# A change to a kernel

A Trainium2 kernel in Tile for eight cores. Each change is traced through the code before it is run; then its result is given, and at the end why.

## The inputs

From the reference program:

~~~python
D_MODEL = 1024
BATCH = 1
SEQ = 256
DEPTH = 4
HEAD_DIM = 64
N_HEADS = D_MODEL // HEAD_DIM
D_FF = 2816
NORM_EPS = 1e-6
N_MIXERS = 3
REL_BUCKETS = 32
REL_MAX_DIST = 1024
QBLK = 128
A_KV_HEADS = 2
A_WINDOW = 128
B_KV_GROUPS = 4
CMP_LEN = 32
CMP_STRIDE = 16
CMP_HIDDEN = 256
SLC_BLK = 64
SLC_TOPK = 16
B_WINDOW = 512
B_QCHUNK = 128
MOBA_BLK = 256
MOBA_TOPK = 3
MOBA_QCHUNK = 64
NEG = -1e30
TINY = 1e-30
A_IN = N_HEADS * HEAD_DIM + 2 * A_KV_HEADS * HEAD_DIM
B_IN = N_HEADS * HEAD_DIM + 6 * B_KV_GROUPS * HEAD_DIM + 3 * N_HEADS
C_IN = 3 * N_HEADS * HEAD_DIM
N_A_LAYERS = (DEPTH + 2) // 3
N_B_LAYERS = (DEPTH + 1) // 3
N_C_LAYERS = DEPTH // 3
kernel_name = "hybrid_swa_nsa_moba_macaron"
_drawn_inputs = setup_float32
def setup_float32(seed: int = 0) -> dict:
    key = jax.random.key(0)
    ks = jax.random.split(key, 16)
    f32 = jnp.float32
    hd = N_HEADS * HEAD_DIM
    def nrm(k, shape, fan_in):
        return jax.random.normal(k, shape, f32) * fan_in ** -0.5
    return {
        "x": jax.random.normal(ks[0], (BATCH, SEQ, D_MODEL), f32),
        "rel_bias": 0.5 * jax.random.normal(ks[1], (REL_BUCKETS, N_HEADS), f32),
        "norm_g": 1.0 + 0.05 * jax.random.normal(ks[2], (DEPTH, 6, D_MODEL), f32),
        "ffn_w_in": nrm(ks[3], (DEPTH, 2, D_MODEL, 2 * D_FF), D_MODEL),
        "ffn_w_out": nrm(ks[4], (DEPTH, 2, D_FF, D_MODEL), D_FF),
        "a_w_in": nrm(ks[5], (N_A_LAYERS, D_MODEL, A_IN), D_MODEL),
        "a_w_out": nrm(ks[6], (N_A_LAYERS, hd, D_MODEL), hd),
        "a_sinks": jax.random.normal(ks[7], (N_A_LAYERS, N_HEADS), f32),
        "b_w_in": nrm(ks[8], (N_B_LAYERS, D_MODEL, B_IN), D_MODEL),
        "b_w_out": nrm(ks[9], (N_B_LAYERS, hd, D_MODEL), hd),
        "b_cmp_pos": 0.5 * jax.random.normal(ks[10], (N_B_LAYERS, 2, CMP_LEN, HEAD_DIM), f32),
        "b_cmp_w1": nrm(ks[11], (N_B_LAYERS, 2, CMP_LEN * HEAD_DIM, CMP_HIDDEN), CMP_LEN * HEAD_DIM),
        "b_cmp_w2": nrm(ks[12], (N_B_LAYERS, 2, CMP_HIDDEN, HEAD_DIM), CMP_HIDDEN),
        "c_w_in": nrm(ks[13], (N_C_LAYERS, D_MODEL, C_IN), D_MODEL),
        "c_w_out": nrm(ks[14], (N_C_LAYERS, hd, D_MODEL), hd),
    }
def setup_float32(seed=0):
    import zlib
    import numpy as np
    out = dict(_drawn_inputs(seed))
    spreads = {}
    factors = {}
    for name, (base, spread) in spreads.items():
        noise = np.random.default_rng([zlib.crc32(name.encode()), seed]).standard_normal(out[name].shape)
        drawn = base * np.exp(spread * noise) if base else spread * noise
        out[name] = __import__('jax').numpy.asarray(drawn.astype(out[name].dtype))
    for name, factor in factors.items():
        out[name] = (out[name] * factor).astype(out[name].dtype)
    return out
def setup_inputs():
    return {k: jnp.asarray(v).astype(jnp.bfloat16) for k, v in setup_float32(0).items()}
~~~

## The kernel

This version passes the check below. Parts that the changes do not touch are left out, as marked.

~~~python
import numpy as np
import ml_dtypes
import concourse.bass as bass
import concourse.tile as tile
from concourse import mybir
BF = mybir.dt.bfloat16
F32 = mybir.dt.float32
I32 = mybir.dt.int32
ACT = mybir.ActivationFunctionType
ALU = mybir.AluOpType
AX = mybir.AxisListType
GROUPS = [list(range(8))]
NEG = -1e30
CLAMP = -1e29
EPS = 1e-6
D = 1024
FF = 2816
FC = FF // 8
DEPTH = 4
MAGIC = 1597163007.0
RC0, RC1, RC2 = 1.91755947, -1.33602820, 0.418452658
BUCKET_STARTS = [(i, i) for i in range(17)] + [
    (21, 17), (27, 18), (35, 19), (46, 20), (59, 21), (77, 22), (99, 23),
    (128, 24), (166, 25), (216, 26),
]
def input_shard_spec():
    return {}
def _bucket_of(dist):
    b = 0
    for start, bucket in BUCKET_STARTS:
        if dist >= start:
            b = bucket
    return b
def _constants():
    ident = np.eye(128, dtype=np.float32)
    flip = np.eye(128, dtype=np.float32)[::-1].copy()
    onehot = np.zeros((128, 768), dtype=np.float32)
    for variant, window in ((0, 128), (1, 512)):
        for n in range(383):
            dist = n - 127
            col = variant * 384 + n
            if dist < 0 or dist >= window:
                onehot[32, col] = NEG
            else:
                onehot[_bucket_of(dist), col] = 1.0
    cmp_mask = np.zeros((128, 64), dtype=np.float32)
    for half in range(2):
        for hd in range(2):
# ... lines 49 to 53 left out
            cmp_mask[:, c + (7 if half == 0 else 15):c + 16] = CLAMP
    eps = np.zeros((128, 128), dtype=np.float32)
    eps[0] = float(np.float32(EPS).astype(ml_dtypes.bfloat16))
    eps[1] = EPS - eps[0]
    ones = np.ones((128, 16), dtype=np.float32)
    return np.concatenate([ident, flip, onehot, cmp_mask, eps, ones], axis=1)
def interleave(*streams):
    live = []
    for n, g in enumerate(streams):
        if g is not None:
            t = next(g, None)
            if t is not None:
                live.append([t, n, g])
    while live:
        first = min(live, key=lambda e: (e[0], e[1]))
        t = next(first[2], None)
        if t is None:
            live.remove(first)
        else:
            first[0] = max(t, first[0])
def stretched(stream, a, b):
    for t in stream:
        yield a * t + b
def merged(*streams):
    live = []
    for n, g in enumerate(streams):
        t = next(g, None)
        if t is not None:
            live.append([t, n, g])
    while live:
        first = min(live, key=lambda e: (e[0], e[1]))
        yield first[0]
        t = next(first[2], None)
        if t is None:
            live.remove(first)
        else:
            first[0] = max(t, first[0])
class _Kernel:
    def __init__(self, tc, ins, out):
        self.tc, self.nc, self.ins, self.out = tc, tc.nc, ins, out
        self.loaded = {}
        self.queue = []
        self.credit = 0
    def sync_dep(self, later, earlier):
        self.tc.add_manual_dep(
            later.ins,
            earlier.ins.name,
            mybir.DependencyInfo(mybir.DependencyClass.Sync, mybir.DependencyReason.DATA),
            reason="paced load",
        )
    def plan_weights(self):
        ins, pid, W = self.ins, self.pid, self.wpool
        def ffn(i, w):
            t_in = W.tile([128, 8, 2, FC], BF, name="w_in", tag="w_in", bufs=4)
            t_out = W.tile([128, 3, D], BF, name="w_out", tag="w_out", bufs=4)
            src = ins["ffn_w_in"][i, w].rearrange("(k p) (u f) -> p k u f", p=128, u=2)
            srco = ins["ffn_w_out"][i, w]
            jobs = []
            for k in range(0, 8, 4):
                for u in range(2):
                    jobs.append((t_in[:, k:k + 4, u], src[:, k:k + 4, u, bass.ds(pid * FC, FC)], 368))
            for t in range(3):
                m = min(128, FC - t * 128)
                jobs.append((t_out[0:m, t, :], srco[bass.ds(pid * FC + t * 128, m), :], m * D // 512))
            return (t_in, t_out), jobs
        def wo(name, j):
            t = W.tile([128, D], BF, name="w_mix_out", tag="w_mix_out", bufs=2)
            return t, [(t[:], ins[name][j, bass.ds(pid * 128, 128), :], 264)]
        def cols(t, c0, src, start, n):
            return (t[:, :, c0:c0 + n], src[:, :, bass.ds(start, n)], max(n * 4, 40))
        def mix_a(j):
            t = W.tile([128, 8, 320], BF, name="w_mix", tag="w_mix", bufs=2)
            src = ins["a_w_in"][j].rearrange("(k p) f -> p k f", p=128)
            g = self.nc.s_assert_within(pid >> 2, 0, 1) * 64
            jobs = [
                cols(t, 0, src, pid * 128, 128),
                cols(t, 128, src, g + 1024, 64),
                cols(t, 256, src, g + 1152, 64),
            ]
            o, more = wo("a_w_out", j)
            return (t, o), jobs + more
        def mix_b():
            t = W.tile([128, 8, 776], BF, name="w_mix", tag="w_mix", bufs=2)
            src = ins["b_w_in"][0].rearrange("(k p) f -> p k f", p=128)
            g = self.nc.s_assert_within(pid >> 1, 0, 3) * 64
            jobs = [cols(t, 0, src, pid * 128, 128)]
            for c, idx in ((128, 0), (256, 1), (384, 2), (512, 4), (640, 3), (704, 5)):
                jobs.append(cols(t, c, src, g + 1024 + idx * 256, 64))
            jobs.append(cols(t, 768, src, pid * 6 + 2560, 6))
            o, more = wo("b_w_out", 0)
            return (t, o), jobs + more
        def cmp():
            jobs = []
            w1 = W.tile([128, 2, 16, 256], BF, name="w_cmp1", tag="w_cmp1", bufs=1)
            w2 = W.tile([128, 2, 2, 2, 64], BF, name="w_cmp2", tag="w_cmp2", bufs=1)
            for kv in range(2):
                s1 = ins["b_cmp_w1"][0, kv].rearrange("(i p) c -> p i c", p=128)
                for q in range(2):
                    jobs.append((w1[:, kv, q * 8:q * 8 + 8, :], s1[:, q * 8:q * 8 + 8, :], 528))
                s2 = ins["b_cmp_w2"][0, kv].rearrange("(h p) c -> p h c", p=128)
                for dup in range(2):
                    jobs.append((w2[:, kv, :, dup, :], s2, 64))
            return (w1, w2), jobs
        def mix_c():
            t = W.tile([128, 8, 384], BF, name="w_mix", tag="w_mix", bufs=2)
            src = ins["c_w_in"][0].rearrange("(k p) f -> p k f", p=128)
            jobs = [cols(t, u * 128, src, pid * 128 + u * 1024, 128) for u in range(3)]
            o, more = wo("c_w_out", 0)
            return (t, o), jobs + more
# ... lines 163 to 172 left out
    def next_job(self):
        while not self.queue:
            if self.next_group >= len(self.order):
                return None
            key, make = self.order[self.next_group]
            self.next_group += 1
            tiles, jobs = make()
            self.loaded[key] = tiles
            self.queue = [(key, job) for job in jobs]
        return self.queue.pop(0)
    def pump(self, budget, after=None):
        budget += self.credit
        while budget > 0:
            job = self.next_job()
            if job is None:
                return
            key, (dst, src, size) = job
            d = self.nc.sync.dma_start(out=dst, in_=src)
            if after is not None:
                self.sync_dep(d, after)
            budget -= size
        self.credit = budget
    def weights(self, key):
        while key not in self.loaded or any(k == key for k, _ in self.queue):
            self.pump(1 - self.credit)
        return self.loaded[key]
    def sem(self):
        s = self.cc.sems[self.sem_i]
        self.sem_i += 1
        return s
    def all_gather(self, half, src):
        g = self.hbuf[half]
        sem = self.sem()
        inc = self.cc.remote_dma_broadcast_einops(
            g[:], src, remote_sem=sem, repeat="R p f -> S p R f")
        self.cc.wait_inc(sem, inc, acquire=[g[:]])
        return g
    def hk(self, half, k):
        return self.hbuf[half][:].rearrange("p r (k t) -> p r k t", k=8)[:, :, k, :]
    def gain(self, tbl, i, j):
        c = (i * 6 + j) * 8
        return tbl[:, c:c + 8].unsqueeze(2).broadcast_to([128, 8, 16])
    def rsqrt_ops(self, v, times):
        S = self.small
        eng = self.nc.vector
        yield times[0]
        y = S.tile([128, 16], F32, name="y0")
        eng.tensor_scalar(y[:].bitcast(I32), v.bitcast(I32), -0.5, MAGIC, ALU.mult, ALU.add)
        self.yq = (y, None)
        yield times[1]
        a = S.tile([128, 16], F32, name="na")
        eng.tensor_tensor(a[:], y[:], y[:], ALU.mult)
        yield times[2]
        w = S.tile([128, 16], F32, name="nw")
        eng.tensor_tensor(w[:], a[:], v, ALU.mult)
        yield times[3]
        p = S.tile([128, 16], F32, name="np")
        eng.tensor_scalar(p[:], w[:], RC2, RC1, ALU.mult, ALU.add)
        yield times[4]
        q = S.tile([128, 16], F32, name="nq")
        eng.tensor_tensor(q[:], p[:], w[:], ALU.mult)
        self.yq = (y, q)
    def mean_square(self, sq, eps, scale, v=None):
        nc = self.nc
        if v is None:
            v = self.psum.tile([128, 16], F32, name="ps_ms", tag="py", bufs=1)[:]
        nc.tensor.matmul(v, eps, scale, start=True, stop=False, skip_group_check=True)
        for k in range(8):
            nc.tensor.matmul(v, self.mean1[:], sq[:, k, :], start=False, stop=(k == 7), skip_group_check=True)
        return v
    def raw_gather(self, half, i, j):
        hg = self.small.tile([128, 8, 16], BF, name="hg")
        self.nc.vector.tensor_tensor(hg[:], self.x[half][:], self.gain(self.gains, i, j), ALU.mult)
        self.all_gather(half, hg[:].rearrange("p k t -> p (k t)"))
    def scale_ops(self, half, sq, t_ms, times):
        nc, S = self.nc, self.small
        yield t_ms
        ms = self.mean_square(sq, self.eps_rows, self.one_cols)
        yield from self.rsqrt_ops(ms, times)
        y, q = self.yq
        yield times[5]
        r = S.tile([128, 16], F32, name="rown")
        last = nc.vector.scalar_tensor_tensor(r[:], q[:], RC0, y[:], ALU.add, ALU.mult)
        v = S.tile([128, 16], F32, name="vsb")
        nc.vector.tensor_copy(v[:], ms)
        self.v2[half] = v
        self.scale_gather(half, r)
        self.pump(self.slot_bytes, after=last)
    def scale_gather(self, half, r):
        dst = self.rall[half]
        sem = self.sem()
        inc = self.cc.remote_dma_broadcast_einops(dst[:], r[:], remote_sem=sem, repeat="R p f -> S p R f")
        self.cc.wait_inc(sem, inc, acquire=[dst[:]])
    def rb(self, half, m):
        return self.rall[half][0:m].rearrange("p r t -> p (r t)")
    def tail(self, half, i, j, ffn, nxt):
        nc, S = self.nc, self.small
        yield 1.05
        both = self.psum.tile([128, 9, 16], F32, name="ps_y", tag="py", bufs=1)
        ps, ms = both[:, 0:8], both[:, 8]
        for b in range(2):
            for s in range(8):
                nc.tensor.matmul(ps[:, 4 * b:4 * b + 4].rearrange("p k t -> p (k t)"), self.ident[:],
                                 self.recv[half][b][:, s, :], start=(b == 0 and s == 0), stop=(s == 7),
                                 skip_group_check=True)
        yield 1.8
        sq = S.tile([128, 8, 16], BF, name="sqy")
        nc.scalar.activation(sq[:], ps, ACT.Square)
        last = nxt is None
        if not last:
            ygg = S.tile([128, 8, 16], F32, name="ygg")
            nc.vector.tensor_tensor(ygg[:], ps, self.gain(self.pairs_h if ffn else self.pairs, i, j), ALU.mult)
        yield 2.12
        if ffn:
            v = self.mean_square(sq, self.eps4[:], self.v2[half][:], ms)
        else:
            v = self.mean_square(sq, self.eps_rows, self.one_cols, ms)
        yield 2.45
        yg = S.tile([128, 8, 16], F32, name="yg")
        nc.vector.tensor_tensor(yg[:], ps, self.gain(self.gains_h if ffn else self.gains, i, j), ALU.mult)
        u = S.tile([128, 8, 16], F32, name="nu")
        ug = S.tile([128, 8, 16], F32, name="nug")
        for now in self.rsqrt_ops(v, (2.65, 2.85, 3.05, 3.25, 3.5)):
            if now == 3.05:
                yield 2.9
                y0 = self.yq[0][:].unsqueeze(1).broadcast_to([128, 8, 16])
                if not last:
                    nc.gpsimd.tensor_tensor(ug[:], ygg[:], y0, ALU.mult)
                nc.gpsimd.tensor_tensor(u[:], yg[:], y0, ALU.mult)
            yield now
        q = self.yq[1][:].unsqueeze(1).broadcast_to([128, 8, 16])
        yield 3.75
        if not last:
            tg = S.tile([128, 8, 16], F32, name="tg")
            nc.vector.scalar_tensor_tensor(tg[:], q, RC0, ug[:], ALU.add, ALU.mult)
            yield 4.05
            hg = S.tile([128, 8, 16], BF, name="hg")
            nc.vector.tensor_tensor(hg[:], tg[:], self.xg[half][:], ALU.add)
            self.all_gather(half, hg[:].rearrange("p k t -> p (k t)"))
        yield 4.2
        t = S.tile([128, 8, 16], F32, name="yn")
        nc.vector.scalar_tensor_tensor(t[:], q, RC0, u[:], ALU.add, ALU.mult)
        yield 4.4
        if last:
            xb = self.work.tile([128, 8, 16], BF, name="xb")
            nc.vector.tensor_tensor(xb[:], t[:], self.x[half][:], ALU.add)
            yield 7.5
            self.finish(half, xb)
            return
        xn = self.xpool.tile([128, 8, 16], F32, name="xn", tag=f"x{half}")
        nc.vector.tensor_tensor(xn[:], t[:], self.x[half][:], ALU.add)
        self.x[half] = xn
        yield 4.6
        sq = self.squares(half)
        self.next_gained(half, *nxt)
        yield from self.scale_ops(half, sq, 5.66, (6.0, 6.15, 6.35, 6.55, 6.75, 6.95))
    def squares(self, half):
        sq = self.small.tile([128, 8, 16], BF, name="sq")
        self.nc.scalar.activation(sq[:], self.x[half][:], ACT.Square)
        return sq
    def next_gained(self, half, i, j):
        if (i * 6 + j + 2) * 8 < 192:
            xg = self.xpool.tile([128, 8, 16], F32, name="xg", tag=f"xg{half}")
            self.nc.gpsimd.tensor_tensor(xg[:], self.x[half][:], self.gain(self.gains, i, j + 2), ALU.mult)
            self.xg[half] = xg
    def project(self, half, lhs, rhs, nk, t0, t1):
        nc = self.nc
        yield t0
        banks = [self.psum.tile([128, 4, 128], F32, name="ps_c", tag="pc", bufs=2) for _ in range(2)]
        for t in range(nk):
            if t == nk - 1:
                yield t1
            for k in range(8):
                nc.tensor.matmul(banks[k // 4][:, k % 4, :], lhs(t, k), rhs(t),
                                 start=(t == 0 and k % 4 == 0), stop=(t == nk - 1),
                                 skip_group_check=True)
        ysb = []
        sem = self.sem()
        total = 0
        for b in range(2):
            yield t1 + (0.35, 0.6)[b]
            y = self.work.tile([128, 8, 4, 16], BF, name=f"ysb{b}")
# ... lines 355 to 366 left out
        self.cc.wait_inc(sem, total, acquire=[r[:] for r in self.recv[half]])
        if nk == 1:
            yield t1 + 0.6
            self.warm(5)
    def warm(self, n):
        for _ in range(n):
            self.nc.tensor.matmul(self.scratch[:], self.ident[:], self.onehot[:, 0:256], start=True, stop=True)
    def ffn(self, half, i, w):
        nc = self.nc
        w_in, w_out = self.weights(("ffn", i, w))
        aT = self.work.tile([128, 3, 128], BF, name="aT")
        def rows(t):
            return min(128, FC - t * 128)
        events = []
        mm = ((0.0, 0.5), (1.0, 2.0), (2.5, 3.0))
        silu = ((1.7, 1.9, 1.95, 2.3), (2.1, 2.3, 2.4, 2.8), (3.3, 3.4, 3.6, 3.9))
        banks = {}
        g, th, p = {}, {}, {}
        def gemm(t, u):
            m = rows(t)
            ps = self.psum.tile([128, 128], F32, name="ps_a", tag="pa", bufs=4)
            banks[t, u] = ps
            for k in range(8):
                nc.tensor.matmul(ps[0:m, :], w_in[:, k, u, t * 128:t * 128 + m], self.hk(half, k),
                                 start=(k == 0), stop=(k == 7))
        def gemms_as_loaded():
            for t in range(2):
                for u in range(2):
                    banks[t, u] = self.psum.tile([128, 128], F32, name="ps_a", tag="pa", bufs=4)
            for k in range(8):
                for (t, u), ps in banks.items():
                    nc.tensor.matmul(ps[:], w_in[:, k, u, t * 128:t * 128 + 128], self.hk(half, k),
                                     start=(k == 0), stop=(k == 7))
        def act(t, stage):
            m = rows(t)
            if stage == 0:
                g[t] = self.work.tile([128, 128], F32, name="g")
                nc.vector.tensor_tensor(g[t][0:m], banks[t, 0][0:m], self.rb(half, m), ALU.mult)
            elif stage == 1:
                th[t] = self.work.tile([128, 128], F32, name="th")
                nc.scalar.activation(th[t][0:m], g[t][0:m], ACT.Tanh, scale=0.5)
                if t < 2:
                    nc.scalar.activation(th[t][0:m], th[t][0:m], ACT.Copy, bias=1.0)
            elif stage == 2:
                p[t] = self.work.tile([128, 128], F32, name="p")
                nc.vector.tensor_tensor(p[t][0:m], g[t][0:m], banks[t, 1][0:m], ALU.mult)
            else:
                if t < 2:
                    nc.gpsimd.tensor_tensor(aT[0:m, t, :], th[t][0:m], p[t][0:m], ALU.mult)
                else:
                    nc.vector.scalar_tensor_tensor(aT[0:m, t, :], th[t][0:m], 1.0, p[t][0:m], ALU.add, ALU.mult)
        for t in range(3):
            for u in range(2):
                if (i, w, half) != (0, 0, 0) or t == 2:
                    events.append((mm[t][u], gemm, t, u))
                elif t + u == 0:
                    events.append((0.0, lambda *_: gemms_as_loaded(), 0, 0))
            for stage in range(4):
                events.append((silu[t][stage], act, t, stage))
        out = self.project(
            half,
            lambda t, k: w_out[0:rows(t), t, k * 128:k * 128 + 128],
            lambda t: aT[0:rows(t), t, :],
            3, 4.1, 5.1)
        early = next(out)
        events.append((early, None, 0, 0))
        events.sort(key=lambda e: e[0])
        t_out = None
        for t, fn, x, y in events:
            if t_out is not None and t_out <= t:
                yield t_out
                t_out = next(out)
            yield t
            if fn is None:
                t_out = next(out)
            else:
                fn(x, y)
        yield t_out
        yield from out
        if w == 0 and half == 1 and i % 3 < 2:
            yield 7.3
# ... lines 448 to 451 left out
    def repeat_keys(self, i):
        w, _ = self.weights(("mix", i))
        for n in range(4 if i % 3 == 1 else 1):
            c = 128 + 128 * n
            self.nc.vector.tensor_copy(w[:, :, c + 64:c + 128], w[:, :, c:c + 64])
    def scaled(self, out, ps, half, lo=0):
        n = out.shape[0]
        r = self.rall[half][lo:lo + n].rearrange("p r t -> p (r t)")
        self.nc.vector.tensor_tensor(out, ps, r, ALU.mult)
    def lin_T(self, half, w, c0):
        ps = self.psum.tile([128, 128], F32, name="ps_q", tag="pa", bufs=4)
        for k in range(8):
            self.nc.tensor.matmul(ps[:], w[:, k, c0:c0 + 128], self.hk(half, k), start=(k == 0), stop=(k == 7))
        return ps
    def lin_N(self, half, w, c0, n):
        ps = self.psum.tile([128, 128], F32, name="ps_n", tag="pa", bufs=4)
        for k in range(8):
            self.nc.tensor.matmul(ps[0:n, :], w[:, k, c0:c0 + n], self.hk(half, k), start=(k == 0), stop=(k == 7))
        return ps
    def v_evac(self, half, ps, n):
        vT = self.work.tile([128, 128], BF, name="vT")
        self.scaled(vT[0:n, :], ps[0:n, :], half)
        return vT
    def flipped(self, vT, n):
        pt = self.psum.tile([128, 128], BF, name="ps_nt", tag="pa", bufs=4)
        self.nc.tensor.transpose(pt[:, 0:n], vT[0:n, :], self.ident[0:n, 0:n])
        return pt[:, 0:n]
    def score_bias(self, half, hd, bias, sink=None):
        nc = self.nc
        nk = half + 1
        ps = self.psum.tile([128, 512], F32, name="ps_s", tag="pc", bufs=2)
        for kt in range(nk):
            off = (half - kt) * 128
            nc.tensor.matmul(ps[:, kt * 128:kt * 128 + 128], bias[:, hd, off:off + 128], self.flip[:],
                             start=(kt == 0), stop=False, skip_group_check=True)
        if sink is not None:
            nc.tensor.matmul(ps[:, nk * 128:nk * 128 + 1], self.ident[:], sink[:, hd:hd + 1],
                             start=False, stop=True, skip_group_check=True)
        return ps
    def score_add(self, ps, hd, qT, kT, n):
        lo = hd * 64
        self.nc.tensor.matmul(ps[:, 0:n], qT[lo:lo + 64, :], kT[lo:lo + 64, 0:n], start=False, stop=True,
                              skip_group_check=True)
    def row_max(self, nm, ps):
        self.nc.vector.tensor_reduce(nm, ps, AX.X, ALU.max, negate=True)
    def exps(self, ps, nm, den, n):
        p = self.work.tile([128, 258], BF, name="p_exp", bufs=6)
        self.nc.scalar.activation(p[:, 0:n], ps[:, 0:n], ACT.Exp, bias=nm, accum_out=den)
        return p
    def p_transposed(self, p, n):
        nc = self.nc
        nk = -(-n // 128)
        m = min(n, 128)
        ps = self.psum.tile([128, nk * 128], BF, name="ps_t", tag="pa", bufs=4)
        for kt in range(nk):
            nc.tensor.transpose(ps[0:m, kt * 128:kt * 128 + 128], p[:, kt * 128:kt * 128 + m], self.ident[:])
        return ps
    def evacuated(self, ps, n, engine):
        nk = -(-n // 128)
        m = min(n, 128)
        pT = self.work.tile([128, 256], BF, name="pT", bufs=6)
        if engine is self.nc.vector:
            engine.tensor_copy(pT[0:m, 0:nk * 128], ps[0:m, :])
        else:
            engine.activation(pT[0:m, 0:nk * 128], ps[0:m, :], ACT.Copy)
        return pT
    def plain_mixer(self, half, w, wo, nv, vcol, bias, sink=None):
        nc, S = self.nc, self.small
        nk = half + 1
        n = nk * 128
        nx = n if sink is None else n + 1
        yield 0.0
        if half == 0:
            self.kT = self.kvp.tile([128, 256], BF, name="kT", tag="kT0")
            self.vN = self.kvp.tile([128, 2, 134], BF, name="vN", tag="vN")
# ... lines 527 to 542 left out
        nm = S.tile([128, 2], F32, name="nm", bufs=8)
        den = S.tile([128, 2], F32, name="den", bufs=8)
# ... lines 545 to 566 left out
        rd = S.tile([128, 2], F32, name="rd", bufs=8)
# ... lines 568 to 573 left out
        po = self.psum.tile([128, 3, 2, 64], F32, name="ps_o", tag="py", bufs=1)
        for hd in range(2):
            yield 4.35 + 0.25 * hd
            for kt in range(nk):
                nc.tensor.matmul(po[:, 0, hd, :], pT[hd][:, kt * 128:kt * 128 + 128],
                                 vN[:, kt, vcol(hd):vcol(hd) + 64], start=(hd == 0 and kt == 0),
                                 stop=(kt == nk - 1), skip_group_check=True)
        self.warm(2)
        yield 4.85
        o = self.work.tile([128, 2, 64], BF, name="o_gated", bufs=6)
        nc.vector.tensor_tensor(o[:], po[:, 0], rd[:].unsqueeze(2).broadcast_to([128, 2, 64]), ALU.mult)
        yield from self.attn_out(half, [o], wo, 5.1)
    def attn_out(self, half, os, wo, t0):
        nc = self.nc
        yield t0
        pt = self.psum.tile([128, 128], F32, name="ps_ot", tag="pa", bufs=4)
        for n, o in enumerate(os):
            nc.tensor.matmul(pt[:], o[:].rearrange("p h d -> p (h d)"), self.ident[:],
                             start=(n == 0), stop=(n == len(os) - 1))
        self.warm(3)
        yield t0 + 0.25
        oT = self.work.tile([128, 128], BF, name="oT")
        nc.vector.tensor_copy(oT[:], pt[:])
        yield from self.project(half, lambda t, k: wo[:, k * 128:k * 128 + 128], lambda t: oT[:], 1, t0 + 0.5, t0 + 0.55)
    def q_evac(self, half, ps):
        qT = self.work.tile([128, 128], BF, name="qT")
        self.nc.vector.scalar_tensor_tensor(qT[:], ps[:], 0.125, self.rb(half, 128), ALU.mult, ALU.mult)
        return qT
    def mixer_a(self, half, i):
        w, wo = self.weights(("mix", i))
        j = i // 3
        return self.plain_mixer(half, w, wo, 64, lambda hd: 0, self.bias_a, self.sink[:, j])
    def mixer_c(self, half, i):
        w, wo = self.weights(("mix", i))
        return self.plain_mixer(half, w, wo, 128, lambda hd: hd * 64, self.bias_b)
    def pos_bias(self, kv):
        nc = self.nc
        w1, _ = self.weights("cmp")
        ps = self.psum.tile([128, 2], F32, name="ps_pb", tag="pa", bufs=4)
        for hh in range(2):
            for q in range(16):
                nc.tensor.matmul(ps[:, hh:hh + 1], w1[:, kv, q, hh * 128:hh * 128 + 128],
                                 self.posT[:, kv * 16 + q:kv * 16 + q + 1],
                                 start=(hh == 0 and q == 0), stop=(q == 15), skip_group_check=True)
        nc.scalar.activation(self.hbias[:, kv], ps[:], ACT.Copy)
    def mixer_b(self, half, i):
        nc, S = self.nc, self.small
# ... lines 621 to 623 left out
        if half == 0:
            self.ks = self.kvp.tile([128, 256], BF, name="kTs", tag="kT0")
            self.kw = self.kvp.tile([128, 256], BF, name="kTw", tag="kT1")
            self.vN = self.kvp.tile([128, 2, 134], BF, name="vNb", tag="vN")
            self.c2 = [self.kvp.tile([128, 260], BF, name=f"c2_{kv}", tag=f"c2_{kv}") for kv in range(2)]
            self.hg = self.kvp.tile([128, 2, 2, 16], BF, name="hg", tag="hg")
            self.kcb = self.kvp.tile([128, 2, 16], BF, name="kcb", tag="kcb")
# ... lines 631 to 635 left out
        nm = S.tile([128, 6], F32, name="nm6", bufs=2)
        den = S.tile([128, 6], F32, name="den6", bufs=2)
        gc = S.tile([128, 6], F32, name="gc6", bufs=2)
        po = [None]
        os = []
        def c2_evac(kv, ps):
            self.scaled(c2[kv][0:64, h0 + 1:h0 + 129], ps[0:64, :], half)
            self.scaled(c2[kv][64:128, h0:h0 + 128], ps[64:128, :], half, 64)
        def compress(kv):
            ps = self.psum.tile([128, 2, 8], F32, name="ps_h", tag="pa", bufs=4)
            for hh in range(2):
                for q in range(16):
                    c = 16 * n0 + 2 * q + 1
                    nc.tensor.matmul(ps[:, hh, 0:nb], w1[:, kv, q, hh * 128:hh * 128 + 128],
                                     c2[kv][:, c:c + 16 * nb - 15:16],
                                     start=(hh == 0 and q == 0), stop=(q == 15), skip_group_check=True)
            return ps
        def gelu(kv, ps, t):
            yield t
            hx = S.tile([128, 2, 8], F32, name="hx")
# ... lines 656 to 658 left out
            h2 = S.tile([128, 2, 8], F32, name="h2")
# ... lines 660 to 666 left out
            h3 = S.tile([128, 2, 8], F32, name="h3")
# ... lines 668 to 671 left out
        def local(br, kT, t_bias, t, evacs):
            yield t_bias
            sc = self.psum.tile([128, 2, n], F32, name="ps_s", tag="pc", bufs=2)
# ... lines 675 to 700 left out
            for hd in range(2):
                yield max(t + 2.4 + 0.45 * hd, 6.95)
                if po[0] is None:
                    po[0] = self.psum.tile([128, 3, 2, 64], F32, name="ps_o", tag="py", bufs=1)
# ... lines 705 to 708 left out
        def gates(lo, hi, t):
            yield t
            g = gc[:, lo:hi]
            nc.vector.tensor_scalar(g, den[:, lo:hi], 1e-30, 2.0, ALU.max, ALU.mult)
            yield t + 0.2
            nc.vector.reciprocal(g, g)
            yield t + 0.4
            nc.vector.scalar_tensor_tensor(g, gth[:, lo:hi], 1.0, g, ALU.add, ALU.mult)
        def gated(br, t):
            yield t
            o = self.work.tile([128, 2, 64], BF, name="o_gated", bufs=6)
            nc.vector.tensor_tensor(o[:], po[0][:, br], gc[:, 2 * br:2 * br + 2].unsqueeze(2).broadcast_to([128, 2, 64]),
                                    ALU.mult)
            os.append(o)
        def lead():
            nonlocal hk, hv, gth
            yield 0.0
            if half == 0:
                nc.gpsimd.memset(kcb[:], 0.0)
            nc.gpsimd.memset(qp[:], 0.0)
            pkc = self.lin_T(half, w, 128)
            yield 0.5
# ... lines 731 to 739 left out
            for hd in range(2):
                yield 2.2 + 0.2 * hd
                lo = hd * 64
                nc.vector.scalar_tensor_tensor(qp[lo:lo + 64, hd, :], psq[lo:lo + 64, :], 0.125,
                                               self.rall[half][lo:lo + 64].rearrange("p r t -> p (r t)"),
                                               ALU.mult, ALU.mult)
            yield 2.6
            c2_evac(1, pvc)
# ... lines 748 to 770 left out
            gth = S.tile([128, 6], F32, name="gth")
            nc.scalar.activation(gth[:].rearrange("p (b h) -> p h b", b=3), pgn.rearrange("p (h b) -> p h b", h=2),
                                 ACT.Tanh, scale=0.5)
        def late(fn, t):
            yield t
            yield from fn()
        def compressed():
            yield 4.7
            pk = self.psum.tile([128, 16], F32, name="ps_kc", tag="pa", bufs=4)
# ... lines 780 to 783 left out
            for hd in range(2):
                lo = hd * 64
                nc.scalar.activation(kcb[lo:lo + 64, hd, n0:n0 + nb], pk[lo:lo + 64, 0:nb], ACT.Copy, scale=0.5)
            yield 5.45
            sc = self.psum.tile([128, 2, 16], F32, name="ps_sc", tag="pa", bufs=4)
            scf = sc[:].rearrange("p h n -> p (h n)")
            cm = self.cmask[:, half * 32:half * 32 + 32]
            nc.tensor.matmul(scf, self.ident[:], cm, start=True, stop=False)
            kcf = kcb[:].rearrange("p h n -> p (h n)")
            for hd in range(2):
                nc.tensor.matmul(scf, qp[:, hd, :], kcf, start=False, stop=(hd == 1))
            yield 5.75
            nc.vector.tensor_reduce(nm[:, 0:2], sc[:], AX.X, ALU.max, negate=True)
            yield 6.5
            p = [self.exps(sc[:, hd], nm[:, hd:hd + 1], den[:, hd:hd + 1], nn) for hd in range(2)]
            yield 7.15
            pv = self.psum.tile([128, 64], F32, name="ps_vc", tag="pa", bufs=4)
            for hh in range(2):
                nc.tensor.matmul(pv[0:nn, :], hg[:, 1, hh, 0:nn], w2[:, 1, hh, 0, :], start=(hh == 0), stop=(hh == 1))
            pts = self.psum.tile([128, 256], BF, name="ps_t", tag="pa", bufs=4)
            for hd in range(2):
                nc.tensor.transpose(pts[0:nn, hd * 128:hd * 128 + 128], p[hd][:, 0:nn], self.ident[:])
            yield 7.4
            vcb = self.work.tile([128, 64], BF, name="vcb")
            nc.scalar.activation(vcb[0:nn, :], pv[0:nn, :], ACT.Copy, scale=0.5)
            pT = self.work.tile([128, 256], BF, name="pT", bufs=6)
            nc.scalar.activation(pT[0:nn, :], pts[0:nn, :], ACT.Copy)
            self.warm(1)
            yield 7.8
            for hd in range(2):
                nc.tensor.matmul(po[0][:, 0, hd, :], pT[0:nn, hd * 128:hd * 128 + 128], vcb[0:nn, :],
                                 start=False, stop=True, skip_group_check=True)
        hk = hv = gth = None
        qp = self.kvp.tile([128, 2, 128], BF, name="qpad", tag="qpad")
        yield from merged(
            lead(), late(lambda: gelu(0, hk, 3.4), 3.35), late(lambda: gelu(1, hv, 5.85), 5.8), compressed(),
            local(1, ks, 3.6, 4.1, (nc.vector, nc.vector)), local(2, kw, 3.65, 4.4 + 0.1, (nc.scalar, nc.scalar)),
            gates(0, 6, 7.2), gated(1, 7.85), gated(2, 8.1), gated(0, 8.3))
        yield from self.attn_out(half, os, wo, 8.6)
    def finish(self, half, xb):
        nc = self.nc
        fin = self.work.tile([16, D], BF, name="fin", bufs=2)
        ps = self.psum.tile([16, 8, 128], BF, name="ps_f", tag="py", bufs=1)
        for k in range(8):
            nc.tensor.transpose(ps[:, k, :], xb[:, k, :], self.ident[:])
        nc.vector.tensor_copy(fin[:], ps[:].rearrange("p k t -> p (k t)"))
        sem = self.sem()
        dst = self.fin[half]
        inc = self.cc.remote_dma_broadcast_einops(dst[:], fin[:], remote_sem=sem, repeat="R p f -> S (R p) f")
        self.cc.wait_inc(sem, inc, acquire=[dst[:]])
        nc.sync.dma_start(out=self.out[0, half * 128:half * 128 + 128, :], in_=dst[:])
    def setup(self):
        nc, C, ins = self.nc, self.const, self.ins
        pid = self.pid
        xin = C.tile([32, D], BF, name="xin")
# ... lines 839 to 842 left out
        cst = C.tile([128, consts.shape[1]], BF, name="cst")
        nc.scalar.dma_start(out=cst[:], in_=cdram[:, :])
        self.ident = cst[:, 0:128]
        self.flip = cst[:, 128:256]
        onehot = self.onehot = cst[:, 256:1024]
        self.cmask = cst[:, 1024:1088]
        graw = C.tile([128, 2, 128], BF, name="graw")
# ... lines 850 to 852 left out
        praw = C.tile([32, 128], BF, name="praw")
        nc.scalar.dma_start(out=praw[:], in_=ins["b_cmp_pos"][0].rearrange("v (i l) d -> (v i) (l d)", l=2))
        tab = C.tile([33, 16], BF, name="tab")
        nc.vector.memset(tab[32:33, :], 1.0)
        nc.scalar.dma_start(out=tab[0:32, :], in_=ins["rel_bias"][:, :])
        self.mean1 = C.tile([128, 128], BF, name="mean1")
        nc.vector.memset(self.mean1[:], 1.0 / D)
        self.eps4 = C.tile([128, 128], F32, name="eps4")
        nc.vector.memset(self.eps4[:], 0.0)
        nc.vector.memset(self.eps4[0:1, :], 4.0 * EPS)
        self.eps_rows = cst[:, 1088:1216]
        self.one_cols = cst[:, 1216:1232]
        self.pump(4 * 368)
        self.slot_bytes = 768
        sraw = C.tile([128, 2, 2], BF, name="sraw")
        for j in range(2):
            src = ins["a_sinks"][j:j + 1, bass.ds(pid * 2, 2)]
            nc.sync.dma_start(out=sraw[:, j, :], in_=src.broadcast_to([128, 2]))
        self.sink = sraw
        self.hbias = C.tile([128, 2, 2], F32, name="hbias")
        self.warm(3)
        psx = self.psum.tile([128, 8, 32], BF, name="ps_x", tag="pc", bufs=2)
        psg = self.psum.tile([128, 192], BF, name="ps_g", tag="pc", bufs=2)
        nc.tensor.transpose(psg[:, 0:128], graw[:, 0, :], self.ident)
        nc.tensor.transpose(psg[:, 128:192], graw[0:64, 1, :], self.ident[0:64, 0:64])
        for k in range(8):
            nc.tensor.transpose(psx[:, k, :], xin[:, k * 128:k * 128 + 128], self.ident[0:32, 0:32])
        self.gains = C.tile([128, 192], F32, name="gains")
        nc.vector.tensor_copy(self.gains[:], psg[:])
        self.x = [self.xpool.tile([128, 8, 16], F32, name="xn", tag=f"x{h}") for h in range(2)]
        nc.vector.tensor_copy(self.x[0][:], psx[:, :, 0:16])
        self.raw_gather(0, 0, 0)
        sq = [self.squares(0)]
        nc.vector.tensor_copy(self.x[1][:], psx[:, :, 16:32])
        self.raw_gather(1, 0, 0)
        sq.append(self.squares(1))
        for h in range(2):
            self.slot_bytes = (768, 1400)[h]
            for _ in self.scale_ops(h, sq[h], 0, (0,) * 6):
                pass
        self.gains_h = C.tile([128, 192], F32, name="gains_h")
        nc.scalar.activation(self.gains_h[:], self.gains[:], ACT.Copy, scale=0.5)
        self.xg = [None, None]
        for h in range(2):
            self.next_gained(h, 0, 0)
        self.pairs = C.tile([128, 192], F32, name="pairs")
        self.pairs_h = C.tile([128, 192], F32, name="pairs_h")
        for pairs, first in ((self.pairs_h, self.gains_h), (self.pairs, self.gains)):
            nc.gpsimd.tensor_tensor(pairs[:, 0:184], first[:, 0:184], self.gains[:, 8:192], ALU.mult)
        psp = self.psum.tile([128, 32], BF, name="ps_p", tag="pc", bufs=2)
        nc.tensor.transpose(psp[:], praw[:], self.ident[0:32, 0:32])
        self.posT = C.tile([128, 32], BF, name="posT")
        nc.scalar.activation(self.posT[:], psp[:], ACT.Copy)
        etile = C.tile([16, 768], BF, name="etile")
        for v in range(2):
            pse = self.psum.tile([16, 384], F32, name="ps_e", tag="pc", bufs=2)
            nc.tensor.matmul(pse[:], tab[:], onehot[0:33, v * 384:v * 384 + 384], start=True, stop=True)
            nc.scalar.activation(etile[:, v * 384:v * 384 + 384], pse[:], ACT.Copy)
        ed = self.dpool.tile([16, 768], BF, name="ed")
# ... lines 912 to 917 left out
    def run(self):
        tc, nc = self.tc, self.nc
        with (
            tc.sbuf_pool(name="const", bufs=1) as self.const,
            tc.sbuf_pool(name="weights", bufs=1) as self.wpool,
            tc.sbuf_pool(name="work", bufs=3) as self.work,
            tc.sbuf_pool(name="small", bufs=4) as self.small,
            tc.sbuf_pool(name="xs", bufs=2) as self.xpool,
            tc.sbuf_pool(name="kv", bufs=2) as self.kvp,
            tc.psum_pool(name="psum", bufs=1) as self.psum,
            tc.tile_pool(name="dram", bufs=1, space=bass.MemoryType.DRAM) as self.dpool,
        ):
            self.recv = [[self.const.tile([128, 8, 64], BF, name=f"recv{h}{b}") for b in range(2)] for h in range(2)]
            self.hbuf = [self.const.tile([128, 8, 128], BF, name=f"hbuf{h}") for h in range(2)]
            self.rall = [self.const.tile([128, 8, 16], F32, name=f"rall{h}") for h in range(2)]
            self.v2 = [None, None]
            self.fin = [self.const.tile([128, D], BF, name=f"fin{h}") for h in range(2)]
            self.pid = nc.sync.partition_id()
            self.bias_a = self.const.tile([128, 2, 256], BF, name="bias0")
            self.bias_b = self.const.tile([128, 2, 256], BF, name="bias1")
            self.scratch = self.psum.tile([128, 256], F32, name="ps_w", tag="pw", bufs=1)
            self.plan_weights()
            steps = []
            for i in range(DEPTH):
                steps.append(("ffn", i, 0, (i, 2)))
                steps.append(("mix", i, None, (i, 4)))
                steps.append(("ffn", i, 1, (i + 1, 0) if i + 1 < DEPTH else None))
            shared = [t[:] for t in self.recv[0] + self.recv[1] + self.hbuf + self.rall + self.fin]
            self.sem_i = 0
            with tc.collective(replica_groups=GROUPS, shared_outs=shared, sems=74) as self.cc:
                with tc.manual_schedule():
# ... lines 949 to 951 left out
                    for kind, i, w, nxt in steps:
                        for half in range(2):
                            self.slot_bytes = 1500 if slot < 7 else 1250
                            slot += 1
                            if kind == "ffn":
                                main = self.ffn(half, i, w)
                                after = (half, i, 1 if w == 0 else 5, True, nxt)
                            else:
                                main = (self.mixer_a, self.mixer_b, self.mixer_c)[i % 3](half, i)
                                after = (half, i, 3, False, nxt)
                            if kind == "mix" and tail is not None:
                                tail = stretched(tail, 1.5, 1.0) if i == 1 else stretched(tail, 1.0, 0.5)
                            interleave(main, tail)
                            tail = self.tail(*after)
                    interleave(tail, None)
def kernel(tc, ins, outs):
    _Kernel(tc, ins, outs[0]).run()
~~~

## The check

Each version is built for the chip and then run in the instruction-level simulator with its race detector on. The run must end, and the outputs must be finite and agree with the reference within bounds. A version can fail by a data race, a semaphore race, a deadlock, NaN or inf, wrong values, a read of memory that it has not written, or a refusal by the build. The simulator fills memory that was never written with NaN and refuses most reads of bytes that still belong to an earlier tile. Tile gives a tile its slot at its first write; tiles of one tag take their slots in the order in which the code first writes them, while other ready work may be reordered; a deadlock over slots is found when the kernel is built.

## Change 1, to the kernel above

~~~diff
--- before.py
+++ after.py
@@ -5,7 +5,6 @@
 from concourse import mybir
 BF = mybir.dt.bfloat16
 F32 = mybir.dt.float32
-I32 = mybir.dt.int32
 ACT = mybir.ActivationFunctionType
 ALU = mybir.AluOpType
 AX = mybir.AxisListType
@@ -17,8 +16,6 @@
 FF = 2816
 FC = FF // 8
 DEPTH = 4
-MAGIC = 1597163007.0
-RC0, RC1, RC2 = 1.91755947, -1.33602820, 0.418452658
 BUCKET_STARTS = [(i, i) for i in range(17)] + [
     (21, 17), (27, 18), (35, 19), (46, 20), (59, 21), (77, 22), (99, 23),
     (128, 24), (166, 25), (216, 26),
@@ -213,29 +210,16 @@
         c = (i * 6 + j) * 8
         return tbl[:, c:c + 8].unsqueeze(2).broadcast_to([128, 8, 16])
     def rsqrt_ops(self, v, times):
-        S = self.small
-        eng = self.nc.vector
         yield times[0]
-        y = S.tile([128, 16], F32, name="y0")
-        eng.tensor_scalar(y[:].bitcast(I32), v.bitcast(I32), -0.5, MAGIC, ALU.mult, ALU.add)
-        self.yq = (y, None)
+        c = self.small.tile([128, 16], F32, name="vc")
+        self.nc.vector.tensor_copy(c[:], v)
         yield times[1]
-        a = S.tile([128, 16], F32, name="na")
-        eng.tensor_tensor(a[:], y[:], y[:], ALU.mult)
-        yield times[2]
-        w = S.tile([128, 16], F32, name="nw")
-        eng.tensor_tensor(w[:], a[:], v, ALU.mult)
-        yield times[3]
-        p = S.tile([128, 16], F32, name="np")
-        eng.tensor_scalar(p[:], w[:], RC2, RC1, ALU.mult, ALU.add)
-        yield times[4]
-        q = S.tile([128, 16], F32, name="nq")
-        eng.tensor_tensor(q[:], p[:], w[:], ALU.mult)
-        self.yq = (y, q)
-    def mean_square(self, sq, eps, scale, v=None):
+        y = self.small.tile([128, 16], F32, name="vr")
+        self.last = self.nc.gpsimd.tensor_scalar(y[:], c[:], -0.5, None, ALU.pow)
+        self.vy = (c, y)
+    def mean_square(self, sq, eps, scale):
         nc = self.nc
-        if v is None:
-            v = self.psum.tile([128, 16], F32, name="ps_ms", tag="py", bufs=1)[:]
+        v = self.psum.tile([128, 16], F32, name="ps_ms", tag="pw", bufs=1)[:]
         nc.tensor.matmul(v, eps, scale, start=True, stop=False, skip_group_check=True)
         for k in range(8):
             nc.tensor.matmul(v, self.mean1[:], sq[:, k, :], start=False, stop=(k == 7), skip_group_check=True)
@@ -249,15 +233,9 @@
         yield t_ms
         ms = self.mean_square(sq, self.eps_rows, self.one_cols)
         yield from self.rsqrt_ops(ms, times)
-        y, q = self.yq
-        yield times[5]
-        r = S.tile([128, 16], F32, name="rown")
-        last = nc.vector.scalar_tensor_tensor(r[:], q[:], RC0, y[:], ALU.add, ALU.mult)
-        v = S.tile([128, 16], F32, name="vsb")
-        nc.vector.tensor_copy(v[:], ms)
-        self.v2[half] = v
+        self.v2[half], r = self.vy
         self.scale_gather(half, r)
-        self.pump(self.slot_bytes, after=last)
+        self.pump(self.slot_bytes, after=self.last)
     def scale_gather(self, half, r):
         dst = self.rall[half]
         sem = self.sem()
@@ -268,51 +246,41 @@
     def tail(self, half, i, j, ffn, nxt):
         nc, S = self.nc, self.small
         yield 1.05
-        both = self.psum.tile([128, 9, 16], F32, name="ps_y", tag="py", bufs=1)
-        ps, ms = both[:, 0:8], both[:, 8]
+        ps = self.psum.tile([128, 8, 16], F32, name="ps_y", tag="py", bufs=1)[:]
         for b in range(2):
             for s in range(8):
                 nc.tensor.matmul(ps[:, 4 * b:4 * b + 4].rearrange("p k t -> p (k t)"), self.ident[:],
                                  self.recv[half][b][:, s, :], start=(b == 0 and s == 0), stop=(s == 7),
                                  skip_group_check=True)
-        yield 1.8
+        yield 1.85
         sq = S.tile([128, 8, 16], BF, name="sqy")
         nc.scalar.activation(sq[:], ps, ACT.Square)
         last = nxt is None
         if not last:
             ygg = S.tile([128, 8, 16], F32, name="ygg")
             nc.vector.tensor_tensor(ygg[:], ps, self.gain(self.pairs_h if ffn else self.pairs, i, j), ALU.mult)
-        yield 2.12
+        yield 2.1
         if ffn:
-            v = self.mean_square(sq, self.eps4[:], self.v2[half][:], ms)
+            v = self.mean_square(sq, self.eps4[:], self.v2[half][:])
         else:
-            v = self.mean_square(sq, self.eps_rows, self.one_cols, ms)
-        yield 2.45
+            v = self.mean_square(sq, self.eps_rows, self.one_cols)
+        yield 2.3
         yg = S.tile([128, 8, 16], F32, name="yg")
         nc.vector.tensor_tensor(yg[:], ps, self.gain(self.gains_h if ffn else self.gains, i, j), ALU.mult)
-        u = S.tile([128, 8, 16], F32, name="nu")
-        ug = S.tile([128, 8, 16], F32, name="nug")
-        for now in self.rsqrt_ops(v, (2.65, 2.85, 3.05, 3.25, 3.5)):
-            if now == 3.05:
-                yield 2.9
-                y0 = self.yq[0][:].unsqueeze(1).broadcast_to([128, 8, 16])
-                if not last:
-                    nc.gpsimd.tensor_tensor(ug[:], ygg[:], y0, ALU.mult)
-                nc.gpsimd.tensor_tensor(u[:], yg[:], y0, ALU.mult)
-            yield now
-        q = self.yq[1][:].unsqueeze(1).broadcast_to([128, 8, 16])
-        yield 3.75
+        yield from self.rsqrt_ops(v, (2.65, 2.85))
+        y = self.vy[1][:].unsqueeze(1).broadcast_to([128, 8, 16])
         if not last:
+            yield 3.0
             tg = S.tile([128, 8, 16], F32, name="tg")
-            nc.vector.scalar_tensor_tensor(tg[:], q, RC0, ug[:], ALU.add, ALU.mult)
-            yield 4.05
+            nc.vector.tensor_tensor(tg[:], ygg[:], y, ALU.mult)
+            yield 3.25
             hg = S.tile([128, 8, 16], BF, name="hg")
             nc.vector.tensor_tensor(hg[:], tg[:], self.xg[half][:], ALU.add)
             self.all_gather(half, hg[:].rearrange("p k t -> p (k t)"))
-        yield 4.2
+        yield 3.5
         t = S.tile([128, 8, 16], F32, name="yn")
-        nc.vector.scalar_tensor_tensor(t[:], q, RC0, u[:], ALU.add, ALU.mult)
-        yield 4.4
+        nc.vector.tensor_tensor(t[:], yg[:], y, ALU.mult)
+        yield 3.8
         if last:
             xb = self.work.tile([128, 8, 16], BF, name="xb")
             nc.vector.tensor_tensor(xb[:], t[:], self.x[half][:], ALU.add)
@@ -322,10 +290,10 @@
         xn = self.xpool.tile([128, 8, 16], F32, name="xn", tag=f"x{half}")
         nc.vector.tensor_tensor(xn[:], t[:], self.x[half][:], ALU.add)
         self.x[half] = xn
-        yield 4.6
+        yield 4.05
         sq = self.squares(half)
         self.next_gained(half, *nxt)
-        yield from self.scale_ops(half, sq, 5.66, (6.0, 6.15, 6.35, 6.55, 6.75, 6.95))
+        yield from self.scale_ops(half, sq, 4.68, (4.9, 5.0))
     def squares(self, half):
         sq = self.small.tile([128, 8, 16], BF, name="sq")
         self.nc.scalar.activation(sq[:], self.x[half][:], ACT.Square)
@@ -370,7 +338,8 @@
             self.warm(5)
     def warm(self, n):
         for _ in range(n):
-            self.nc.tensor.matmul(self.scratch[:], self.ident[:], self.onehot[:, 0:256], start=True, stop=True)
+            ps = self.psum.tile([128, 256], F32, name="ps_w", tag="pa", bufs=4)
+            self.nc.tensor.matmul(ps[:], self.ident[:], self.onehot[:, 0:256], start=True, stop=True)
     def ffn(self, half, i, w):
         nc = self.nc
         w_in, w_out = self.weights(("ffn", i, w))
@@ -378,8 +347,8 @@
         def rows(t):
             return min(128, FC - t * 128)
         events = []
-        mm = ((0.0, 0.5), (1.0, 2.0), (2.5, 3.0))
-        silu = ((1.7, 1.9, 1.95, 2.3), (2.1, 2.3, 2.4, 2.8), (3.3, 3.4, 3.6, 3.9))
+        mm = ((0.0, 0.5), (1.5, 2.15), (2.6, 3.0))
+        silu = ((1.2, 1.5, 1.45, 1.9), (2.1, 2.5, 2.75, 2.95), (3.35, 3.55, 3.7, 4.1))
         banks = {}
         g, th, p = {}, {}, {}
         def gemm(t, u):
@@ -427,7 +396,7 @@
             half,
             lambda t, k: w_out[0:rows(t), t, k * 128:k * 128 + 128],
             lambda t: aT[0:rows(t), t, :],
-            3, 4.1, 5.1)
+            3, 3.6, 4.7)
         early = next(out)
         events.append((early, None, 0, 0))
         events.sort(key=lambda e: e[0])
@@ -888,7 +857,7 @@
         sq.append(self.squares(1))
         for h in range(2):
             self.slot_bytes = (768, 1400)[h]
-            for _ in self.scale_ops(h, sq[h], 0, (0,) * 6):
+            for _ in self.scale_ops(h, sq[h], 0, (0, 0)):
                 pass
         self.gains_h = C.tile([128, 192], F32, name="gains_h")
         nc.scalar.activation(self.gains_h[:], self.gains[:], ACT.Copy, scale=0.5)
@@ -935,7 +904,6 @@
             self.pid = nc.sync.partition_id()
             self.bias_a = self.const.tile([128, 2, 256], BF, name="bias0")
             self.bias_b = self.const.tile([128, 2, 256], BF, name="bias1")
-            self.scratch = self.psum.tile([128, 256], F32, name="ps_w", tag="pw", bufs=1)
             self.plan_weights()
             steps = []
             for i in range(DEPTH):
~~~

### Trace

1. Hunks in order.
 - Imports and constants: `I32`, `MAGIC`, `RC0..RC2` are removed.
 - `rsqrt_ops`: the five VectorE operations become one copy `vc` (PSUM to SBUF) and one GpSimd `tensor_scalar` with `ALU.pow` into `vr`. The new attributes are `self.last` and `self.vy`.
 - `mean_square`: it loses parameter `v` and always takes a tile of tag `pw`, bufs=1.
 - `scale_ops`: `self.v2[half], r = self.vy`, and the pump goes after `self.last`.
 - `tail`: `ps_y` shrinks to [128,8,16] on tag `py`, `nu` and `nug` go, and the times change.
 - `warm`: it writes a fresh tile of tag `pa` (bufs=4) per matmul instead of `self.scratch`.
 - `ffn`: `mm`, `silu` and the project times change.
 - `setup`: two times instead of six. `run`: the scratch tile goes.

2. Leftover names. `I32`, `MAGIC` and `RC*` are used in the printed code only in `rsqrt_ops`, `scale_ops` and `tail`, and all those uses are removed. `self.yq` was read in `scale_ops` and `tail`; both now read `self.vy`. `self.scratch` was read in `warm` alone among printed lines. `S` in `scale_ops` remains bound and unused. The left-out lines could name one of them, but no printed line shows that.

3. PSUM banks. Before: `py` 1, `pc` 2, `pa` 4, `pw` 1, eight in all. After: `py` 1, `pc` 2, `pa` 4, `pw` 1 (now `ps_ms`). Eight again. Tile [128,256] F32 in `pa` is 1 KiB per partition, within one bank. Space closes.

4. Is GpSimd `tensor_scalar` legal? Its input is `c[:]`, an SBUF F32 tile, its output `y[:]` an SBUF F32 tile, so no PSUM operand reaches GpSimd; the copy on VectorE takes the PSUM read. The second operation is absent (`None`). `ALU.pow` on GpSimd is not described by the Trainium skill; the question whether the builder accepts it stays unknown. Its meaning, c to the power -0.5, is the reciprocal root that the old polynomial approximated: r = y(q + RC0). The mean square includes eps, so c > 0: no NaN from a negative base.

5. Values in `tail`. Old: t = (q+RC0)·y0·yg = r·yg. New: `nc.vector.tensor_tensor(t[:], yg[:], y, ALU.mult)`, the same. Old tg = r·ygg, new the same. Broadcast view `y` is [128,8,16] from [128,16], as before. `xg` is added afterwards. Values agree.

6. `self.vy` across interleaved generators. A tail runs beside main, which is an `ffn` or a mixer; neither calls `rsqrt_ops` in printed code. One tail at a time: `interleave(main, tail)` drains both. Within the tail, `rsqrt_ops` sets `vy` after its last yield and the tail reads it directly after with no yield. In `scale_ops` the read is immediate too. No mix-up.

7. `v2` lifetime. `self.v2[half]` now holds the `vc` tile, in pool `small`, bufs=4, tag `vc` by its name. Formerly `vsb` was allocated only in `scale_ops`; now `vc` is allocated in every `rsqrt_ops`, two per tail that has a `nxt`. Is the v2 of one half still live when its slot is reused? List the allocations. Setup: h0 gives vc#0 (v2[0]), h1 gives vc#1 (v2[1]). Steps: ffn half 0 with no tail; ffn half 1 with tail(half 0): its ffn tail calls `mean_square(sq, self.eps4[:], self.v2[half][:])`, reading vc#0, then allocates vc#2 (tail norm), then scale vc#3 (v2[0]). Next, tail(half 1): reads vc#1, then allocates vc#4 in slot 0, whose old owner vc#0 was last read earlier. Then vc#5 (v2[1]) replaces vc#1 as v2[1], read already.

8. Continue into the mixers. tail(mix, half 0): `ffn` is False, so v2 is not read; vc#6, then vc#7 = v2[0] in place of vc#3 (dead, replaced). tail(mix, half 1): vc#8, then vc#9 = v2[1]. Next ffn tail half 0 reads v2[0] = vc#7: allocations between are #8 and #9. Read occurs before vc#10. Then half 1 reads vc#9 after #10, #11. Each is read at distance at most 2 allocations, below 4. The lifetime closes. For `vr`, the last reader is `yn` or the broadcast of r, all before the fourth later one.

9. `ps_ms` on `pw`, bufs=1. In the tail, first `mean_square` writes it; the reader is `vc` alone, issued in `rsqrt_ops` before the second `mean_square`. TensorE waits on the VectorE copy, which waits on those matmuls. No cycle. In setup, h=1's matmul waits on the copy of h=0; also in order.
 Accumulation: `start=True` clears the bank bits, then the group of nine adds; nothing else now shares that bank.

10. `py` order. `ps_y` readers are `sqy`, `ygg` and `yg`, all issued by time 2.3. Other users: `ps_o` of the mixers and `ps_f`. In the mixer, `ps_o` is allocated at 4.35 in `plain_mixer` or at 6.95 in B, and read until `gated`. Beside a mixer the tail is stretched: tail time 1.05 becomes 1.55, 2.3 becomes 2.8 (i≠1); or 1.5·2.3+1 = 4.45 for i = 1, before 6.95. Formerly the second `mean_square` also used `py`, at 5.66 → 6.16 next to `ps_o` of 4.35 to 4.85; it no longer does. Pressure on `py` falls. In the ffn no main use of `py` is printed. At the end, `finish` takes `py` after `ps_y` is done.

11. `warm` in `pa`, bufs=4. This is the riskiest slot question: the tile has a writer and no reader, and takes its slot when its first write comes, which needs one of the four `pa` slots free. Do all four slots hold tiles with a reader depending on something TensorE issues later? If so, the warm matmul never gets a slot, a deadlock found when the kernel is built. Each printed site is checked below.

12. `project` with nk == 1: `self.warm(5)` at t1+0.6, after the last evacuation yield; five tiles W1..W5. Previous `pa` tiles: the three warm tiles of `attn_out`, `ps_ot` and earlier. `ps_ot` is read by `oT`, already issued and needed for the projection itself. W5 reuses W1, same engine, no reader. All older mixer tiles have been consumed by then. Next the new main's first gemms reuse W slots. Closes.

13. `attn_out`: `pt` is written by the matmuls, then `self.warm(3)`, then `oT` reads `pt`. pt plus three warm tiles = four slots: pt, W, W, W. pt is not displaced before `oT` has read it. The W's take slots left by the tiles before `pt`. In `plain_mixer` those are the two W's of `self.warm(2)` and whatever preceded; the `ps_t` tiles are consumed by then (pT is read by the `ps_o` matmuls, already issued). Closes there.

14. `plain_mixer`: `self.warm(2)` after the `ps_o` matmuls; the preceding `pa` tiles include `ps_t` with `pT` evacuations feeding those matmuls. They are needed beforehand by `pT[hd]`. Other uses are left out, but `ps_nt` must be evacuated into `vN`, also read by those matmuls. Closes.

15. `compressed` at 7.4: `nc.scalar.activation(pT..., pts...)` and `vcb` from `pv` are issued, then `self.warm(1)`. The earlier `pa` tiles include `pv`, `pts`, and local's `ps_t` tiles from the merged streams. A `ps_t` allocated in `local` shortly before 7.4 with its evacuation issued later would be four back only if three tiles follow it. Local's yields near it are left out; the printed ones are `max(t + 2.4 + 0.45 * hd, 6.95)` with t = 4.1 and 4.5, i.e. 6.95, 6.95, 6.95, 7.35: those are PV matmuls that need their pT, hence evacuations issued by 7.35. So by 7.4 every local `ps_t` feeding them has its evacuation in order. `ps_pb` and `ps_n` are earlier. After the warm, `ps_ot` is the next `pa` tile. Closes on printed lines.

16. Setup `self.warm(3)`: executed first, tiles W1..W3 with no readers. It reads `self.onehot` and `self.ident` from `cst`, loaded by the scalar DMA above. Then `gemms_as_loaded` takes four `pa` tiles, the banks for t = 0,1.

17. `ffn`'s new order on `pa`. Sorted events: gemm(0,0) 0.0; gemm(0,1) 0.5; act0 s0 1.2; s2 1.45; s1 1.5; gemm(1,0) 1.5; (s1 and gemm(1,0) tie, the sort is stable); s3 1.9; act1 s0 2.1; gemm(1,1) 2.15; act1 s1 2.5; gemm(2,0) 2.6; s2 of t=1 2.75; s3 2.95; gemm(2,1) 3.0; act2 s0 3.35; s1 3.55; project early 3.6; s2 3.7; s3 4.1; last project step 4.7.
 Slots: (0,0) s0, (0,1) s1, (1,0) s2, (1,1) s3, (2,0) reuses s0, whose reader g[0]·(1.2) and nothing else; `banks[0,0]` is read only in stage 0. (2,1) reuses s1, read by stage 2 at 1.45. Issued before. In each t stage 2 needs g from stage 0, issued earlier: 1.2<1.45, 2.1<2.75, 3.35<3.7. act stage 3 follows both. act1 s0 at 2.1 reads banks[1,0], written at 1.5. s2 at 2.75 reads banks[1,1], written at 2.15. act2 s0 3.35 after 2.6; s2 3.7 after 3.0. t=0's stage 2 at 1.45 reads banks[0,1], written at 0.5. All defined.

18. `project` inside ffn: matmuls for t=0,1 at 3.6 need aT written at 1.9 and 2.95; t=2 at 4.7 needs aT at 4.1. Good. The event loop: `t_out` becomes `next(out)` = 4.7 after the early event, later than s3's 4.1, so it is not advanced before it. For half 0 of the first ffn, gemms_as_loaded sits at 0.0 and writes four banks; acts follow. Fine.

19. Does the tail's rall broadcast, now earlier (4.68, then 4.9, 5.0), overwrite `rall[half]` before main of the other half finishes? Main with half 1 runs beside tail(half 0), which writes `rall[0]`, `hbuf[0]`. Their readers were main half 0, earlier in program order: `self.rb(half, m)` up to act2 s0. Remotely, other cores may still be reading their own `rall[0]` when this core sends. The broadcast follows this core's `recv` data, which needs every core's projection, computed after that core's reads of `rall[0]` and `hbuf[0]` (aT depends on them). That dependence is unchanged in ffn. In mixers projection likewise follows the scaled evacuations; every q, k and v feeds it, and B's later reads feed the output. `hbuf`'s send is likewise after `recv`. The `recv` buffers: the new tail reads them at the same time as before.
 For `rall`, also the second scale sends of one half are separated by a full exchange.

20. `self.pump(..., after=self.last)`: previously the earlier instruction was on VectorE, now the GpSimd pow. `sync_dep(d, after)` takes `later.ins, earlier.ins.name`; the result of `nc.gpsimd.tensor_scalar` has `.ins` as other calls return. In setup the pump then follows the pow; weights wait for `hg`-free data, no cycle: pow depends on x and constants only. `self.last` is set by the tail's first `rsqrt_ops` too, but overwritten before the pump.
 Does a paced load target a slot whose readers are later? The weights slots were ordered the same way before; pump calls keep their count, and their place between mains moves a little: from about 6.95 to 5.0. With bufs=4 for `w_in`, a load waits on readers of the slot four back. `nc.sync` then blocks; `partition_id` may share that queue. Readers of that slot belong to an earlier ffn, all issued before. Closes.

21. Order of `xn` at 4.05 versus `scale_ops` at 4.68, `squares` on scalar in between: fine. `next_gained` runs after `hg` has read the old `xg`. GpSimd operations in `tail` are fewer; pow sits between `aT` multiplies, with inputs from VectorE copies only.

22. Weighing. No cycle, lifetime fault or value error was found. The riskiest access is the `warm` tile in `pa`, closed at the mixer by `pT` evacuations preceding it. The remaining doubt is the builder's acceptance of `ALU.pow` on GpSimd and left-out lines of mixer B. The forecast is a pass.

Verdict before the run: it passes the check (chance of passing: 77 in 100).

### Result

The version was refused by the build.

~~~text
AssertionError: tensor_scalar on nc.gpsimd: op0=pow and op1=bypass must each be one of bypass, add, subtract, mult, max, min, is_equal, is_gt, is_ge, is_le, is_lt, the Pool engine's TENSOR_SCALAR op set (neuron-cc: NCC_IXCG966 "Instruction engine check failed (Pool)"; a bit-vector op pair is a Vector-engine-only form there, NCC_IBIR766). not_equal and the bit-vector ops run on nc.vector.tensor_scalar; divide, pow, mod and abs_max on neither engine's tensor_scalar
~~~

## Trying a fix

The build refuses `self.last = self.nc.gpsimd.tensor_scalar(y[:], c[:], -0.5, None, ALU.pow)` in `rsqrt_ops`. The message reads its op0 as pow and its op1, given by no argument, as bypass. Bypass, mult and add are in the Pool set it lists; pow is not, and it runs on neither engine's `tensor_scalar`, so moving the call to `nc.vector` would not help. Step 4 left this acceptance open. It is the only printed use of `ALU.pow`. A repair has to supply c to the power -0.5 from accepted operations and leave `(c, y)` in `self.vy` and the last instruction in `self.last`. The removed formula does so: the integer seed comes from the SBUF copy on VectorE, and mult and add on GpSimd do the rest. A ScalarE `Sqrt` followed by a reciprocal would also do, but adds table switches beside `Exp` and `Tanh`.

~~~diff
--- before.py
+++ after.py
@@ -6,4 +6,7 @@
 BF = mybir.dt.bfloat16
 F32 = mybir.dt.float32
+I32 = mybir.dt.int32
+MAGIC = 1597163007.0
+RC0, RC1, RC2 = 1.91755947, -1.33602820, 0.418452658
 ACT = mybir.ActivationFunctionType
 ALU = mybir.AluOpType
@@ -214,7 +217,20 @@
         c = self.small.tile([128, 16], F32, name="vc")
         self.nc.vector.tensor_copy(c[:], v)
+        s = self.small.tile([128, 16], F32, name="y0")
+        self.nc.vector.tensor_scalar(s[:].bitcast(I32), c[:].bitcast(I32), -0.5, MAGIC, ALU.mult, ALU.add)
         yield times[1]
+        eng = self.nc.gpsimd
+        a = self.small.tile([128, 16], F32, name="na")
+        eng.tensor_tensor(a[:], s[:], s[:], ALU.mult)
+        w = self.small.tile([128, 16], F32, name="nw")
+        eng.tensor_tensor(w[:], a[:], c[:], ALU.mult)
+        p = self.small.tile([128, 16], F32, name="np")
+        eng.tensor_scalar(p[:], w[:], RC2, RC1, ALU.mult, ALU.add)
+        q = self.small.tile([128, 16], F32, name="nq")
+        eng.tensor_tensor(q[:], p[:], w[:], ALU.mult)
+        f = self.small.tile([128, 16], F32, name="nf")
+        eng.tensor_scalar(f[:], q[:], RC0, None, ALU.add)
         y = self.small.tile([128, 16], F32, name="vr")
-        self.last = self.nc.gpsimd.tensor_scalar(y[:], c[:], -0.5, None, ALU.pow)
+        self.last = eng.tensor_tensor(y[:], f[:], s[:], ALU.mult)
         self.vy = (c, y)
     def mean_square(self, sq, eps, scale):
~~~

Every GpSimd operation is now in the listed set, and the integer seed keeps the passing kernel's VectorE form. The result is (q + RC0) times y0, the formula that met the bounds before. Six small tags return or appear, while the larger `nu` and `nug` are gone, so SBUF should close. `self.vy` is still set after the last yield. What remains is a fault that the refusal hid, in the moved schedule or in `warm` on `pa`; the printed orders show none. Chance of passing: 85 in 100.

The patched version passed the check.

The run confirms that the build accepts the split formula and that its values pass; it was not run on a chip. The patch cures the fault and keeps the changed schedule. It gives up the single-operation root: each `rsqrt_ops` call now issues two VectorE and six GpSimd operations. The `Sqrt` alternative was not tried.

## Why change 1 failed

The deciding rule comes from the message: an operation legal as an `ALU` name need not be in the operation set of a given instruction on a given engine. SBUF operands and F32 dtypes do not enter into it.

What protected these lines before the change was that the printed `tensor_scalar` calls used only `ALU.mult`, `ALU.add` and, in `gates`, `ALU.max`, all on VectorE. `setup` drives `rsqrt_ops` before any `tail`, so that call likely raised the assertion.

On a chip. The build refuses this version, so no program exists and nothing reaches a chip.

The trace in hindsight. Step 4 stood at the right line and wrote that "the question whether the builder accepts it stays unknown", then went on to the sign of the base. Step 22 repeated the doubt and still forecast a pass, ranking the `warm` tile as the riskiest access. Legality of memory was checked; legality of the operation on that engine was left open. The printed code gave a warning: every printed GpSimd arithmetic call before the change is `tensor_tensor` with `ALU.mult`, so both `tensor_scalar` on that engine and pow on any engine were new as far as the printed lines show. The exact set is a rule of the builder that the printed code does not show.

Step 13 is right for `plain_mixer` that before `pt`, the last two `pa` tiles are the two of `self.warm(2)`. In mixer B the predecessors differ, and that step did not trace them. The patched version passed with `warm` unchanged.

Step 21 has two slips that do not bear on the refusal. `xn` is written after `yield 3.8`; what follows `yield 4.05` is `squares`. GpSimd operations in a tail are not fewer under the change: in a tail that is not the last, the two multiplies into `ug` and `u` give way to two pows, one in the tail's own `rsqrt_ops` and one through `scale_ops`. In the patched version each pow becomes six operations, twelve in such a tail.

To carry over. When a change moves arithmetic to GpSimd `tensor_scalar`, check each ALU operation against that instruction's own set on that engine; an operation used nowhere else in the kernel should weigh heavily in the forecast, and pow is in neither engine's `tensor_scalar`.
